# A change to a kernel

A Trainium2 kernel in raw Bass. Each change is traced through the code before it is run; then its result is given, and at the end why.

## The inputs

From the reference program:

~~~python
D_MODEL = 1024
BATCH = 1
SEQ = 512
DEPTH = 2
CHUNK = 64
EPS = 1e-6
HEAD_DIM = 64
A_HEADS = 8
A_KV_HEADS = 2
A_WINDOW = 128
A_WIN_CHUNKS = A_WINDOW // CHUNK
A_WIDTH = A_HEADS * HEAD_DIM
N_BUCKETS = 32
MAX_DISTANCE = 128
R_HEADS = 4
R_QK_DIM = 64
R_V_DIM = 128
R_WIDTH = R_HEADS * R_V_DIM
S_HEADS = 8
S_HEAD_DIM = 64
S_D_INNER = S_HEADS * S_HEAD_DIM
S_STATE = 64
S_GROUPS = 2
S_CONV = 4
S_XBC = S_D_INNER + 2 * S_GROUPS * S_STATE
D_MIX = A_WIDTH + R_WIDTH + S_D_INNER
IN_SPLITS = (A_HEADS * HEAD_DIM, A_KV_HEADS * HEAD_DIM, A_KV_HEADS * HEAD_DIM,
             R_HEADS * R_QK_DIM, R_HEADS * R_QK_DIM, R_WIDTH, R_WIDTH,
             S_D_INNER, S_XBC, S_HEADS)
D_IN = sum(IN_SPLITS)
FFN_DIM = 2816
FFN_CONV = 3
kernel_name = 'hybrid_swa_retention_ssd_convffn'
_drawn_inputs = setup_inputs
def setup_inputs(seed: int = 0) -> dict:
    key = jax.random.key(seed)
    ks = jax.random.split(key, 20)
    f32 = jnp.float32
    def nrm(k, shape, s):
        return jax.random.normal(k, shape, f32) * s
    x = nrm(ks[0], (BATCH, SEQ, D_MODEL), 1.0)
    w_in = nrm(ks[1], (DEPTH, D_MODEL, D_IN), D_MODEL ** -0.5)
    w_out = nrm(ks[2], (DEPTH, D_MIX, D_MODEL), D_MIX ** -0.5)
    norm_mix_g = 1.0 + nrm(ks[3], (DEPTH, D_MODEL), 0.02)
    norm_ffn_g = 1.0 + nrm(ks[4], (DEPTH, D_MODEL), 0.02)
    final_norm_g = 1.0 + nrm(ks[5], (D_MODEL,), 0.02)
    rel_bias = nrm(ks[6], (N_BUCKETS, A_HEADS), 0.5)
    attn_sinks = nrm(ks[7], (DEPTH, A_HEADS), 0.5)
    ret_gn_g = 1.0 + nrm(ks[8], (DEPTH, R_WIDTH), 0.02)
    ssm_conv_w = nrm(ks[9], (DEPTH, S_CONV, S_XBC), S_CONV ** -0.5)
    ssm_conv_b = nrm(ks[10], (DEPTH, S_XBC), 0.01)
    dt0 = jnp.exp(jax.random.uniform(ks[11], (DEPTH, S_HEADS), f32, math.log(1e-3), math.log(1e-1)))
    ssm_dt_bias = dt0 + jnp.log(-jnp.expm1(-dt0))
    ssm_A_log = jnp.log(jax.random.uniform(ks[12], (DEPTH, S_HEADS), f32, 1.0, 16.0))
    ssm_D = 1.0 + nrm(ks[13], (DEPTH, S_HEADS), 0.1)
    ssm_norm_g = 1.0 + nrm(ks[14], (DEPTH, S_D_INNER), 0.02)
    ffn_w_up = nrm(ks[15], (DEPTH, D_MODEL, 2 * FFN_DIM), D_MODEL ** -0.5)
    ffn_conv_w = nrm(ks[16], (DEPTH, FFN_CONV, FFN_DIM), FFN_CONV ** -0.5)
    ffn_conv_b = nrm(ks[17], (DEPTH, FFN_DIM), 0.01)
    ffn_w_down = nrm(ks[18], (DEPTH, FFN_DIM, D_MODEL), FFN_DIM ** -0.5)
    return {'x': x, 'w_in': w_in, 'w_out': w_out, 'norm_mix_g': norm_mix_g,
            'norm_ffn_g': norm_ffn_g, 'final_norm_g': final_norm_g, 'rel_bias': rel_bias,
            'attn_sinks': attn_sinks, 'ret_gn_g': ret_gn_g, 'ssm_conv_w': ssm_conv_w,
            'ssm_conv_b': ssm_conv_b, 'ssm_dt_bias': ssm_dt_bias, 'ssm_A_log': ssm_A_log,
            'ssm_D': ssm_D, 'ssm_norm_g': ssm_norm_g, 'ffn_w_up': ffn_w_up,
            'ffn_conv_w': ffn_conv_w, 'ffn_conv_b': ffn_conv_b, 'ffn_w_down': ffn_w_down}
def setup_inputs(seed=0):
    import zlib
    import numpy as np
    out = dict(_drawn_inputs(seed))
    spreads = {}
    factors = {'norm_ffn_g': 2.763,
     'final_norm_g': 19.777,
     'attn_sinks': 184.208,
     'ret_gn_g': 5.254,
     'ssm_conv_b': 5.392,
     'ssm_norm_g': 3.806,
     'ffn_conv_b': 8.0,
     'rel_bias': 2.868}
    for name, (base, spread) in spreads.items():
        noise = np.random.default_rng([zlib.crc32(name.encode()), seed]).standard_normal(out[name].shape)
        drawn = base * np.exp(spread * noise) if base else spread * noise
        out[name] = __import__('jax').numpy.asarray(drawn.astype(out[name].dtype))
    for name, factor in factors.items():
        out[name] = (out[name] * factor).astype(out[name].dtype)
    return out
~~~

## The kernel

This version passes the check below. Parts that the changes do not touch are left out, as marked.

~~~python
import math
import concourse.bass as bass
from concourse import mybir
from contextlib import ExitStack
DEPTH = 2
D, S, P = 1024, 512, 128
KD = D // P
FFN = 2816
FT = FFN // P
HALVES = ((0, 12), (12, 10))
BLK = 128
NB = S // BLK
CH = 64
NCH = S // CH
EPS = 1e-6
NEG = -1e30
TINY = 1e-30
SLOTS = 4
POOL_SQUARES = 2
FIRST_LOADS = "x0 w0 x1 x2 x3 w1 x4 x5 w2 x6 x7 w3".split()
U_CONV, U_K, U_V, U_Q, U_RK, U_RQ, U_RV = (0, 1, 2, 3, 5, 7), 4, 6, 8, 12, 14, 16
GROUP = 4
CONV_ORDER = (0, 1, 2, 5, 3, 7)
TOKEN_GROUPS = (U_RK, U_RV)
U_Z, U_RG = (20, 21, 22, 23), (24, 25, 26, 27)
N_IN = 28
U_OUT = N_IN
U_UP = [U_OUT + 24, 0]
U_DN = [U_UP[0] + 2 * HALVES[0][1], 0]
U_UP[1] = U_DN[0] + 8
U_DN[1] = U_UP[1] + 2 * HALVES[1][1]
N_UNITS = U_DN[1] + 8
N_EV = N_UNITS - 2
def unit_tiles():
    return [8] * N_IN + [4] * 24 + [8] * 24 + [12] * 8 + [8] * 20 + [10] * 8
# ... lines 36 to 59 left out
SEGS, UNIT_END, PACK_END, N_SEGS = segments()
N_PACKS = len(PACK_END)
SEG0 = 5
SCHEDULE = (
# ... lines 64 to 70 left out
def step_of(name):
    head = name.rstrip("0123456789")
    return head, int(name[len(head):]) if len(name) > len(head) else 0
BANKS = {
# ... lines 75 to 78 left out
def banks_of(name):
    if name == "FNORM":
        return BANKS["NORM"]
    return BANKS[name] if name in BANKS else BANKS.get(step_of(name)[0], ())
def bank_uses():
    count, number = [0] * 6, {}
    for name in SCHEDULE + ["FNORM"]:
        head, idx = step_of(name)
        banks = banks_of(name)
        for i, b in enumerate(banks):
            if idx == NB - 1 and (head, b) in (("SB", 1), ("RB", 5)):
                continue
            number[(name, i)] = count[b]
            count[b] += 1
    return number, count
BANK_USE, BANK_TOTAL = bank_uses()
ACT_LINKS = 5
DVE_LINKS = 86
KB = 256
OFF = {}
def lay(name, at, size):
    OFF[name] = (at, at + size)
    return at + size
# ... lines 102 to 120 left out
ARENA = _a
# ... lines 122 to 141 left out
def build(nc, a, out):
    f32, f32r = mybir.dt.float32, mybir.dt.float32r
    ALU, ACT, AX = mybir.AluOpType, mybir.ActivationFunctionType, mybir.AxisListType
    with ExitStack() as ctx:
        def sb(name, shape, dt=f32):
            return ctx.enter_context(nc.sbuf_tensor(name, shape, dt))
        def sem(name):
            return ctx.enter_context(nc.semaphore(name))
        x = sb("x", [P, KD, S])
        h_hi, h_lo = sb("h_hi", [P, KD, S], f32r), sb("h_lo", [P, KD, S], f32r)
        m_hi, m_lo = sb("m_hi", [P, 12, S], f32r), sb("m_lo", [P, 12, S], f32r)
        w_raw = sb("w_raw", [P, SLOTS, 512])
        w_hi, w_lo = sb("w_hi", [P, SLOTS, 512], f32r), sb("w_lo", [P, SLOTS, 512], f32r)
# ... lines 155 to 157 left out
        rstd, ssq = sb("rstd", [P, S]), sb("ssq", [P, S])
        sq = sb("sq", [P, 2, S])
# ... lines 160 to 163 left out
        c_all, p_all = sb("consts", [P, sum(CONSTS.values())]), sb("params", [P, sum(PARAMS.values())])
        consts, par = pieces(c_all, CONSTS), pieces(p_all, PARAMS)
        ident, ones = (consts[n] for n in ("ident", "ones"))
        dvec, sinks = (par[n].rearrange("p (l t) -> p l t", t=4) for n in ("D", "sinks"))
        dt_v, dt_e, dt_u, dt_w, dt_a = (sb(n, [P, 32]) for n in ("dt_v", "dt_e", "dt_u", "dt_w", "dt_a"))
        rstdc, vmean = sb("rstdc", [P, NB]), sb("vmean", [P, NB])
        exp_a = sb("exp_a", [P, 8])
        bias = sb("bias", [P, 4, P])
# ... lines 172 to 174 left out
        scratch = nc.dram_tensor("rel_scratch", (8, 64 * 192), f32, kind="Internal").ap()
        cum_rows = nc.dram_tensor("cum_rows", (8, S), f32, kind="Internal").ap()
        exp_rows = nc.dram_tensor("exp_rows", (8, S), f32, kind="Internal").ap()
        def ar(name, *dims):
            lo, hi = OFF[name]
            v = arena[:, lo:hi]
            if len(dims) == 1:
                return v.rearrange("p (a b) -> p a b", a=dims[0])
            if len(dims) == 2:
                return v.rearrange("p (a b c) -> p a b c", a=dims[0], b=dims[1])
            return v
# ... lines 186 to 202 left out
        relw, relh = ar("relh")[0:32, 0:8], ar("relh")[0:32, 8:]
        relt = ar("relt")[0:8, :]
        sq0 = arena[:, 4 * KB:4 * KB + KD * S].rearrange("p (o s) -> p o s", o=KD)
        yt = arena[:, 0:KD * S].rearrange("p (o s) -> p o s", o=KD)
        dense = [ctx.enter_context(nc.psum_tensor(f"dense{i}", [P, 512], f32)) for i in range(2)]
        M = [ctx.enter_context(nc.psum_tensor(f"mix{i}", [P, 512], f32)) for i in range(6)]
        raw_loaded = [sem(f"raw_loaded{i}") for i in range(SLOTS)]
        hi_ready, lo_ready = sem("w_hi_ready"), sem("w_lo_ready")
        run_done = sem("run_done")
        evac, group_evac = sem("unit_evacuated"), sem("group_unit_evacuated")
        m_ready = [sem(f"mix{i}_ready") for i in range(6)]
        m_free = [sem(f"mix{i}_free") for i in range(6)]
        x_loaded, c_loaded = [sem(f"x_loaded{o}") for o in range(KD)], sem("consts_loaded")
        p_loaded, rel_loaded = sem("params_loaded"), sem("rel_loaded")
# ... lines 217 to 219 left out
        h_hi_ready, h_lo_ready = sem("h_hi_ready"), sem("h_lo_ready")
        sq_ready, ssq_added, rstd_ready = sem("sq_ready"), sem("ssq_added"), sem("rstd_ready")
# ... lines 222 to 238 left out
        r_hi, r_lo = sem("ret_hi"), sem("ret_lo")
        f_scaled, f_conv, f_silu = sem("f_scaled"), sem("f_conv"), sem("f_silu")
        f_prod, f_hi, f_lo = sem("f_prod"), sem("f_hi"), sem("f_lo")
        relt_mm, relt_ready, rel_written = sem("relt_mm"), sem("relt_ready"), sem("rel_written")
        bias_loaded, setup_done = sem("bias_loaded"), sem("setup_done")
        y_ready, stored = sem("y_ready"), sem("stored")
        block = ctx.enter_context(nc.Block())
        def bank(b, parts):
            return M[b][:, :].rearrange("p (a c) -> p a c", a=parts)
        def ready(name, i, l):
            return l * BANK_TOTAL[banks_of(name)[i]] + BANK_USE[(name, i)] + 1
        @block.sync
        def _(sp):
            sp.dma_start(p_all[:, :], a["params"]).then_inc(p_loaded, 16)
            sp.dma_start(ar("relh")[0:32, :], a["rel"]).then_inc(rel_loaded, 16)
            for name in FIRST_LOADS:
                i = int(name[1:])
                if name[0] == "x":
                    sp.dma_start(x[:, i, :], a["xT"][i]).then_inc(x_loaded[i], 16)
                else:
                    sp.dma_start(w_raw[:, i, :], a["w"][i]).then_inc(raw_loaded[i], 16)
            sp.dma_start(wdt_raw[:, :], a["wdt"]).then_inc(wdt_loaded, 16)
            sp.dma_start(c_all[:, :], a["consts"]).then_inc(c_loaded, 16)
            def spread_bias():
                sp.wait_ge(relt_ready, 1)
                sp.dma_start(scratch.rearrange("h (q r) -> h q r", r=192)[:, :, 0:191],
                             relt.unsqueeze(1).broadcast_to([8, CH, 191])).then_inc(rel_written, 16)
            def biases():
                sp.wait_ge(rel_written, 16)
                for h in range(8):
                    t, hh = h // 2, h % 2
                    shear = scratch[h:h + 1, 63:63 + CH * 191].rearrange("o (q r) -> (o q) r", r=191)
                    sp.dma_start(bias[64 * hh:64 * hh + 64, t, :], shear[:, 0:P]).then_inc(bias_loaded, 16)
            for l in range(DEPTH):
                def weights(g0, g1):
                    with sp.Fori(g0, g1) as i:
                        for s in range(SLOTS):
                            sp.wait_ge(lo_ready, i * SLOTS + (l * N_PACKS + SLOTS + s + 1))
                            sp.dma_start(w_raw[:, s, :], a["w"][i * SLOTS + (l * N_PACKS + SLOTS + s)])\
                                .then_inc(raw_loaded[s], 16)
                def spread(n):
                    c = slice(BLK * n, BLK * n + BLK)
                    sp.dma_start(lms[:, n % 2].rearrange("p g j s -> p (g j) s"),
                                 cum_rows[:, c].unsqueeze(0).broadcast_to([P, 8, BLK])).then_inc(bc_loaded[n % 2], 16)
                    if n:
                        for g in range(2):
                            sp.dma_start(css[64 * g:64 * g + 64, n % 2],
                                         exp_rows[4 * g:4 * g + 4, c].unsqueeze(0).broadcast_to([64, 4, BLK]))\
                                .then_inc(ec_loaded[n % 2], 16)
                weights(0, 1)
                if l == 0:
                    spread_bias()
                weights(1, 2)
                if l == 0:
                    biases()
                weights(2, 5)
                sp.wait_ge(rows_done, l + 1)
                sp.wait_ge(m_free[5], ready("CM", 1, l) + 1)
                for i, rows in enumerate((cum_rows, exp_rows)):
                    for b in range(NB):
                        sp.dma_start(rows[:, BLK * b:BLK * b + BLK], crows[32 * b:32 * b + 8, i, :])\
                            .then_inc(cum_written, 16)
                sp.wait_ge(cum_written, (l + 1) * (16 * 2 * NB))
                spread(0)
                spread(1)
                weights(5, 7)
                sp.wait_ge(m_ready[4], ready("SB0", 1, l))
                sp.wait_ge(m_ready[5], ready("SB0", 2, l))
                spread(2)
                weights(7, 8)
                sp.wait_ge(m_ready[4], ready("SB1", 1, l))
                sp.wait_ge(m_ready[5], ready("SB1", 2, l))
                spread(3)
                weights(8, N_PACKS // SLOTS)
            for o in range(KD):
                sp.wait_ge(y_ready, o + 1)
                sp.dma_start(out[o], yt[:, o, :]).then_inc(stored, 16)
            sp.wait_ge(stored, 16 * KD)
        @block.gpsimd
        def _(pool):
            nc.gpsimd.memset(tok[:, :], 0.0).then_inc(lo_ready, SLOTS)
            def low(s, pack):
                pool.wait_ge(hi_ready, pack + 1)
                nc.gpsimd.tensor_tensor(w_lo[:, s, :], w_raw[:, s, :], w_hi[:, s, :].bitcast(f32),
                                        ALU.subtract).then_inc(lo_ready, 1)
            for o in range(POOL_SQUARES):
                pool.wait_ge(x_loaded[o], 16)
                nc.gpsimd.tensor_tensor(ssq[:, :] if o == 0 else sq[:, o % 2, :], x[:, o, :], x[:, o, :],
                                        ALU.mult).then_inc(pool_sq_ready, 1)
                low(o, o)
            for s in range(POOL_SQUARES, SLOTS):
                low(s, s)
            def lows(l, g0, g1):
                with pool.Fori(g0, g1) as i:
                    for s in range(SLOTS):
                        low(s, l * N_PACKS + s + i * SLOTS)
            nc.gpsimd.memset(wdt_g[:, :, :], 0.0).then_inc(wdt_zero, 1)
            pool.wait_ge(p_loaded, 16)
            pool.wait_ge(wdt_loaded, 16)
            pool.wait_ge(wdt_zero, 1)
            with pool.Fori(0, DEPTH) as l:
                nc.gpsimd.tensor_tensor(wdt_g[:, :, 0:8],
                                        wdt_raw[:, bass.ds(l * 64, 64)].rearrange("p (k h) -> p k h", h=8),
                                        par["g"][:, bass.ds(l * 2 * KD, KD)].unsqueeze(2).broadcast_to([P, KD, 8]),
                                        ALU.mult).then_inc(wdt_ready, 1)
                at = 1
                for n in range(2):
                    g = (SEGS[U_Z[2 * n + 1] + 2][-1][0] + 1) // SLOTS
                    lows(l, at, g)
                    at = g
                    pool.wait_ge(z_sq, l * 4 + 2 * n + 2)
                    nc.gpsimd.tensor_tensor(sq[:, 0, :], sq[:, 0, :], sq[:, 1, :], ALU.add).then_inc(z_sum, 1)
                lows(l, at, N_PACKS // SLOTS)
                with pool.If(l < DEPTH - 1):
                    for s in range(SLOTS):
                        low(s, l * N_PACKS + (N_PACKS + s))
        @block.scalar
        def _(act):
            links = [0]
            base = [0]
            def link(ins):
                links[0] += 1
                ins.then_inc(achain, 1)
                act.wait_ge(achain, base[0] + links[0])
            def high_tile(e, o):
                nc.scalar.activation(h_hi[:, o, :], x[:, o, :], ACT.Copy,
                                     scale=gcol(e, o)).then_inc(h_hi_ready, 1)
            def square_tile(e, o):
                if o >= 3:
                    act.wait_ge(ssq_added, e * 7 + o - 2)
                dst = ssq[:, :] if o == 0 else sq[:, o % 2, :]
                nc.scalar.activation(dst, x[:, o, :], ACT.Square).then_inc(sq_ready, 1)
            def norm_tile(e, o, l_evac):
                act.wait_ge(evac, l_evac)
                high_tile(e, o)
                square_tile(e, o)
            def rms(e, name, l):
                act.wait_ge(m_ready[1], ready(name, 0, l))
                nc.scalar.activation(rstd[:, :], M[1][:, :], ACT.Ln, scale=1.0 / D,
                                     bias=par["eps"][:, 0:1]).then_inc(m_free[1], 1)
                act.wait_ge(m_free[1], ready(name, 0, l) + 1)
                nc.scalar.activation(rstd[:, :], rstd[:, :], ACT.Exp, scale=-0.5).then_inc(rstd_ready, 1)
            def gcol(e, o):
                return par["g"][:, bass.ds(e * KD + o, 1)]
            nc.scalar.preload_act_table(ACT.Exp)
            act.wait_ge(p_loaded, 16)
            def first_square(o):
                if o >= KD - 2:
                    act.wait_ge(ssq_added, 1)
                dst = sq[:, o % 2, :] if o >= KD - 2 else sq0[:, o, :]
                nc.scalar.activation(dst, x[:, o, :], ACT.Square).then_inc(sq_ready, 1)
            for name in FIRST_LOADS:
                i = int(name[1:])
                if name[0] == "x":
                    act.wait_ge(x_loaded[i], 16)
                    high_tile(0, i)
                else:
                    act.wait_ge(raw_loaded[i], 16)
                    nc.scalar.activation(w_hi[:, i, :], w_raw[:, i, :], ACT.Copy).then_inc(hi_ready, 1)
                if i >= POOL_SQUARES and name[0] == "x":
                    first_square(i)
            act.wait_ge(c_loaded, 16 * N_CONST_LOADS)
            with act.Fori(0, DEPTH) as l:
                base[0] = l * ACT_LINKS
                links[0] = 0
                packs = [SLOTS]
                def hi_pack(slot, group, free):
                    act.wait_ge(raw_loaded[slot], (l * (N_PACKS // SLOTS) + group + 1) * 16)
                    act.wait_ge(run_done, l * N_SEGS + (SEG0 + free))
                    nc.scalar.activation(w_hi[:, slot, :], w_raw[:, slot, :], ACT.Copy).then_inc(hi_ready, 1)
                def hi_to(last):
                    while packs[0] <= last:
                        p = packs[0]
                        hi_pack(p % SLOTS, p // SLOTS, PACK_END[p - SLOTS])
                        packs[0] += 1
                def conv_silu(n):
                    t = U_CONV.index(n)
                    dst = bcT[:, t, :] if t < 2 else xs[:, t - 2, :]
                    act.wait_ge(conv_summed, l * 6 + CONV_ORDER.index(n) + 1)
                    nc.scalar.activation(dst, dst, ACT.Silu).then_inc(conv_done, 1)
                def split_from(dst, src, done):
                    nc.scalar.activation(dst, src, ACT.Copy).then_inc(done, 1)
                for name in SCHEDULE:
                    step, n = step_of(name)
                    if step == "NORM":
                        rms(0, name, l)
                    elif step == "G":
                        hi_to(SLOTS + n)
                    elif step in ("GQ", "GV"):
                        hi_to(2 * (U_RK if step == "GQ" else U_RV) + SLOTS + n)
                    elif step in ("LQ", "LV"):
                        if n == GROUP - 1:
# ... lines 431 to 435 left out
                    elif step == "D":
                        awaited = n in U_CONV + U_Z + U_RG or n >= U_OUT + 16
                        hi_to(SEGS[n][-1][0] + 2)
                        if awaited:
# ... lines 440 to 444 left out
                        elif n in U_Z:
                            t = U_Z.index(n)
                            act.wait_ge(evac, unit)
                            zt = pad[:, n % 2, 3:3 + S]
                            nc.scalar.activation(zt, zt, ACT.Silu).then_inc(z_silu, 1)
                        elif n in U_RG:
                            t = U_RG.index(n)
# ... lines 452 to 549 left out
                for half, (g0, ng) in enumerate(HALVES):
# ... lines 551 to 573 left out
                    for n in range(U_DN[half], U_DN[half] + 8):
                        hi_to(SEGS[n][-1][0] + 2)
                        if half == 1 and n < U_DN[1] + KD - 1:
                            norm_tile(l * 2 + 2, n - U_DN[1], l * N_EV + n + 1)
                act.wait_ge(evac, l * N_EV + (N_UNITS - 1) + 1)
                square_tile(l * 2 + 2, KD - 1)
                with act.If(l < DEPTH - 1):
# ... lines 581 to 585 left out
        def _(dve):
            V = nc.vector
            links = [0]
            base = [0]
            def link(ins):
                links[0] += 1
                ins.then_inc(dchain, 1)
                dve.wait_ge(dchain, base[0] + links[0])
            def gcol(e, o):
                return par["g"][:, bass.ds(e * KD + o, 1)]
            for i in range(6):
                V.memset(rstd[:, i:i + 1], 0.0).then_inc(m_free[i], 1)
            V.memset(rstd[:, 6:7], 0.0).then_inc(evac, 2)
            V.memset(rstd[:, 7:8], 0.0).then_inc(sq_ready, POOL_SQUARES)
            for i in range(2):
                link(V.memset(pad[:, i, 0:3], 0.0))
            dve.wait_ge(relt_mm, 1)
            V.tensor_copy(relt, dense[0][0:8, 0:191]).then_inc(relt_ready, 1)
            dve.wait_ge(p_loaded, 16)
            def low_tile(e, o):
                dve.wait_ge(h_hi_ready, e * 8 + o + 1)
                V.scalar_tensor_tensor(h_lo[:, o, :], x[:, o, :], gcol(e, o), h_hi[:, o, :].bitcast(f32),
                                       ALU.mult, ALU.subtract).then_inc(h_lo_ready, 1)
            def sum_tile(e, o):
                dve.wait_ge(sq_ready, e * 8 + o + 1)
                if o > 1:
                    dve.wait_ge(ssq_added, e * 7 + o - 1)
                V.tensor_tensor(ssq[:, :], ssq[:, :], sq[:, o % 2, :], ALU.add).then_inc(ssq_added, 1)
            def norm_tile(e, o):
                low_tile(e, o)
                if o:
                    sum_tile(e, o)
            def first_sum(o):
                if o < POOL_SQUARES:
                    dve.wait_ge(pool_sq_ready, o + 1)
                dve.wait_ge(sq_ready, o + 1)
                if o > 1:
                    dve.wait_ge(ssq_added, o - 1)
                src = sq[:, o % 2, :] if o < POOL_SQUARES else sq0[:, o, :]
                V.tensor_tensor(ssq[:, :], ssq[:, :], src, ALU.add).then_inc(ssq_added, 1)
            for o in range(KD):
                low_tile(0, o)
                if o > 2:
                    first_sum(o - 2)
            dve.wait_ge(c_loaded, 16 * N_CONST_LOADS)
            link(V.tensor_copy(ones_r[:, :], ones[:, :]))
            with dve.Fori(0, DEPTH) as l:
                base[0] = l * DVE_LINKS
                links[0] = 3
                for o in (KD - 2, KD - 1):
                    sum_tile(l * 2, o)
                def lo_from(dst, src, hi, done):
                    V.tensor_tensor(dst, src, hi.bitcast(f32), ALU.subtract).then_inc(done, 1)
                def conv(n):
                    t = U_CONV.index(n)
                    dst = bcT[:, t, :] if t < 2 else xs[:, t - 2, :]
                    taps = par["sconv"]
                    i = CONV_ORDER.index(n) % 2
                    link(V.tensor_scalar(dst, pad[:, i, 3:3 + S], taps[:, bass.ds(l * 30 + t * 5 + 3, 1)],
                                         taps[:, bass.ds(l * 30 + t * 5 + 4, 1)], ALU.mult, ALU.add))
                    for k in (2, 1, 0):
                        ins = V.scalar_tensor_tensor(
                            dst, pad[:, i, k:k + S], taps[:, bass.ds(l * 30 + t * 5 + k, 1)],
                            dst, ALU.mult, ALU.add)
                        if k:
                            link(ins)
                    ins.then_inc(conv_summed, 1)
                token_banks = (M[2], M[3], dense[0], dense[1])
                V.memset(ak[:, 0:CH], 0.0)
                V.memset(av[:, 0:CH], 0.0)
                for name in SCHEDULE:
                    step, n = step_of(name)
                    if step == "U":
                        if n == 0:
                            dve.wait_ge(rstd_ready, l * 2 + 1)
                        dve.wait_ge(run_done, l * N_SEGS + (SEG0 + UNIT_END[n]))
                        row = pad[:, CONV_ORDER.index(n) % 2, 3:3 + S]
                        if n < 2:
                            V.tensor_tensor(row, dense[n][:, :], rstd[:, :], ALU.mult).then_inc(evac, 1)
                            dve.wait_ge(evac, l * N_EV + n + 3)
                        else:
                            V.tensor_tensor(row, M[n][:, :], rstd[:, :], ALU.mult).then_inc(group_evac, 1)
                            dve.wait_ge(group_evac, l * 2 + n - 1)
                        conv(n)
                    elif step == "D":
                        dve.wait_ge(run_done, l * N_SEGS + (SEG0 + UNIT_END[n]))
                        d = dense[n % 2]
                        row = pad[:, n % 2, 3:3 + S]
# ... lines 674 to 684 left out
                        if n >= N_IN:
                            o = (n - N_IN) % 8
                            V.tensor_tensor(x[:, o, :], d[:, :], x[:, o, :], ALU.add).then_inc(evac, 1)
                            if n > N_IN + 16:
                                norm_tile(l * 2 + 1, o - 1)
# ... lines 690 to 742 left out
                            V.tensor_tensor(cbm[:, g], bank(2 + g, NB), consts["causal"][:, :].unsqueeze(1)
                                            .broadcast_to([P, NB, P]), ALU.mult).then_inc(m_free[2 + g], 1)
                    elif step == "SA":
                        def heads(t, at):
                            return t[:, at:at + 8].unsqueeze(2).broadcast_to([P, 8, 64])
# ... lines 748 to 841 left out
                            if c == 0:
                                dve.wait_ge(a_hi, l * 8 + 2 * n + 2)
                            V.tensor_tensor(m_lo[:, 4:8, at:at + CH], src,
                                            m_hi[:, 4:8, at:at + CH].bitcast(f32), ALU.subtract)\
                                .then_inc(m_free[av_bank] if c else a_lo, 1)
                    elif step == "QE":
                        if n:
                            dve.wait_ge(rot_done, l * 4 + n)
                        dve.wait_ge(run_done, l * N_SEGS + (SEG0 + UNIT_END[U_RK + n]))
                        src = token_banks[n][:, :].rearrange("p (h d) -> p h d", h=8)
                        dst = qk[:, n, :].rearrange("p (h d) -> p h d", h=8)
                        tmp = rot[:, :].rearrange("p (h d) -> p h d", h=8)
                        cos, sin = (consts[c].rearrange("p (b d) -> p b d", b=NB)[:, n, :].unsqueeze(1)
# ... lines 855 to 859 left out
                        V.scalar_tensor_tensor(tmp[:, :, 32:64], src[:, :, 0:32], rstdc[:, n:n + 1],
                                               sin[:, :, 32:64].broadcast_to([P, 8, 32]),
                                               ALU.mult, ALU.mult).then_inc(evac, 1)
                        dve.wait_ge(evac, l * N_EV + U_RK + n + 1)
                        V.tensor_tensor(qk[:, n, :], qk[:, n, :], rot[:, :], ALU.add).then_inc(rot_done, 1)
                    elif step == "VE":
                        if n:
                            dve.wait_ge(evac, l * N_EV + U_RV + n)
                        dve.wait_ge(run_done, l * N_SEGS + (SEG0 + UNIT_END[U_RV + n]))
                        src = token_banks[n][:, :].rearrange("p (h d) -> p h d", h=4)
                        link(V.tensor_reduce(vmean[:, :], src, AX.X, ALU.add))
                        link(V.tensor_scalar(vmean[:, :], vmean[:, :], rstdc[:, n:n + 1], 1.0 / P, ALU.mult, ALU.mult))
                        V.scalar_tensor_tensor(vtok[:, n], src, rstdc[:, n:n + 1],
                                               vmean[:, :].unsqueeze(2).broadcast_to([P, 4, P]),
                                               ALU.mult, ALU.subtract).then_inc(evac, 1)
                    elif step == "RA":
                        dec = consts["decin"][:, :].rearrange("p (t j s) -> p t j s", t=2, j=2)
# ... lines 877 to 917 left out
                for half, (g0, ng) in enumerate(HALVES):
                    k0 = links[0]
                    e0 = UNIT_END[U_UP[half] - 1]
                    with dve.Fori(0, ng) as i:
# ... lines 922 to 932 left out
                        V.scalar_tensor_tensor(fy, fpad[:, 0:S], par["fconv"][:, bass.ds(fi * 4, 1)],
                                               fy, ALU.mult, ALU.add).then_inc(f_conv, 1)
                        dve.wait_ge(run_done, l * N_SEGS + (SEG0 + e0 + 4) + i * 4)
                        V.tensor_tensor(fb, dense[1][:, :], rstd[:, :], ALU.mult).then_inc(evac, 1)
                        dve.wait_ge(evac, l * N_EV + (U_UP[half] + 2) + i * 2)
                        dve.wait_ge(f_silu, fi + 1)
                        V.tensor_tensor(fg, fs, fb, ALU.mult).then_inc(f_prod, 1)
                        dve.wait_ge(f_prod, fi + 1)
                        dve.wait_ge(f_hi, fi + 1)
                        V.tensor_tensor(m_lo[:, bass.ds(i, 1), :], fg.unsqueeze(1),
                                        m_hi[:, bass.ds(i, 1), :].bitcast(f32), ALU.subtract).then_inc(f_lo, 1)
                    links[0] = k0 + ng
                    for n in range(U_DN[half], U_DN[half] + 8):
                        o = n - U_DN[half]
                        dve.wait_ge(run_done, l * N_SEGS + (SEG0 + UNIT_END[n]))
                        V.tensor_tensor(x[:, o, :], dense[n % 2][:, :], x[:, o, :], ALU.add).then_inc(evac, 1)
                        if half == 1 and o:
                            low_tile(l * 2 + 2, o - 1)
                        if half == 1 and 1 < o < KD - 1:
                            sum_tile(l * 2 + 2, o - 1)
                with dve.If(l < DEPTH - 1):
                    low_tile(l * 2 + 2, KD - 1)
                assert links[0] == 3 + DVE_LINKS, links
            dve.wait_ge(rstd_ready, 2 * DEPTH + 1)
            for o in range(KD):
                V.scalar_tensor_tensor(yt[:, o, :], x[:, o, :], par["g"][:, 2 * DEPTH * KD + o:2 * DEPTH * KD + o + 1],
                                       rstd[:, :], ALU.mult, ALU.mult).then_inc(y_ready, 1)
        @block.tensor
        def _(pe):
            T = nc.tensor
            def mm(dst, lhsT, rhs, start=True, stop=True):
                return T.matmul(dst, lhsT, rhs, start=start, stop=stop)
            pe.wait_ge(rel_loaded, 16)
            mm(dense[0][0:8, 0:191], relw, relh).then_inc(relt_mm, 1)
            mm(dense[1][0:8, 0:8], relw, relw).then_inc(run_done, SEG0)
            pe.wait_ge(relt_ready, 1)
            def last_run(d, run, src_hi, src_lo, wait_for_tile):
                slot, pack, t0, k0, m = run
                pe.wait_ge(hi_ready, pack + 1)
                hi = [w_hi[:, slot, P * (t0 + j):P * (t0 + j) + P] for j in range(m)]
                lo = [w_lo[:, slot, P * (t0 + j):P * (t0 + j) + P] for j in range(m)]
                for j in range(m - 1):
                    wait_for_tile(k0 + j)
                    mm(d, hi[j], src_hi(k0 + j), start=k0 + j == 0, stop=False)
                    mm(d, hi[j], src_lo(k0 + j), start=False, stop=False)
                pe.wait_ge(lo_ready, pack + 1 + SLOTS)
                for j in range(m - 1):
                    mm(d, lo[j], src_hi(k0 + j), start=False, stop=False)
                wait_for_tile(k0 + m - 1)
                mm(d, hi[-1], src_hi(k0 + m - 1), start=False, stop=False)
                mm(d, lo[-1], src_hi(k0 + m - 1), start=False, stop=False)
                mm(d, hi[-1], src_lo(k0 + m - 1), start=False, stop=True).then_inc(run_done, 1)
            def unit(bankno, number, runs, src_hi, src_lo, wait_for_tile=None):
                pe.wait_ge(evac, number + 1)
                d = dense[bankno][:, :]
                last = runs[-1][3] + runs[-1][4] - 1
                for slot, pack, t0, k0, m in runs:
                    if wait_for_tile is not None and k0 + m - 1 == last and m > 1:
                        last_run(d, runs[-1], src_hi, src_lo, wait_for_tile)
                        continue
                    pe.wait_ge(hi_ready, pack + 1)
                    for j in range(m):
                        w = w_hi[:, slot, P * (t0 + j):P * (t0 + j) + P]
# ... lines 996 to 1005 left out
                    ins.then_inc(run_done, 1)
            def h_tile(event):
                def wait(k):
                    pe.wait_ge(h_hi_ready, event * 8 + k + 1)
                    pe.wait_ge(h_lo_ready, event * 8 + k + 1)
                return wait
            h_src = (lambda k: h_hi[:, k, :], lambda k: h_lo[:, k, :])
            def m_src(t0):
                return (lambda k: m_hi[:, t0 + k, :], lambda k: m_lo[:, t0 + k, :])
            def norm(e, name, l):
                pe.wait_ge(c_loaded, 16 * N_CONST_LOADS)
                pe.wait_ge(ssq_added, e * 7 + 7)
                take(name, 0, l)
                mm(M[1][:, :], ones[:, :], ssq[:, :]).then_inc(m_ready[1], 1)
            def take(name, i, l):
                pe.wait_ge(m_free[banks_of(name)[i]], ready(name, i, l))
            with pe.Fori(0, DEPTH) as l:
                def dense_unit(n, src, wait_for_tile=None):
                    runs = [(p % SLOTS, l * N_PACKS + p, t0, k0, m) for p, t0, k0, m in SEGS[n]]
                    unit(n % 2, l * N_EV + n - 2, runs, *src, wait_for_tile)
                token_banks = (M[2], M[3], dense[0], dense[1])
                group_banks = (dense[0], dense[1], M[2], M[3])
                def group_mm(u, k, low, start=False, stop=False):
                    w = (w_lo if low else w_hi)[:, k % SLOTS, P * u:P * u + P]
                    d = group_banks[u][:, :]
                    ins = mm(d, w, h_hi[:, k, :], start, stop)
                    return ins if low else mm(d, w, h_lo[:, k, :], False, False)
                def group_pack(k):
                    h_tile(l * 2)(k)
                    pe.wait_ge(hi_ready, l * N_PACKS + k + 1)
                    for u in range(GROUP):
                        if k == 0 and u < 2:
                            pe.wait_ge(evac, l * N_EV + u + 1)
                        elif k == 0:
                            pe.wait_ge(m_free[u], l * BANK_TOTAL[u] + 1)
                        group_mm(u, k, False, start=k == 0)
                    pe.wait_ge(lo_ready, l * N_PACKS + k + 1 + SLOTS)
                    for u in range(GROUP):
                        ins = group_mm(u, k, True)
                    ins.then_inc(run_done, 1)
                def group_high(u):
                    for k in range(SLOTS, KD):
                        h_tile(l * 2)(k)
                        pe.wait_ge(hi_ready, l * N_PACKS + k + 1)
                        group_mm(u, k, False)
                def group_low(u):
                    for k in range(SLOTS, KD):
                        pe.wait_ge(lo_ready, l * N_PACKS + k + 1 + SLOTS)
                        ins = group_mm(u, k, True, stop=k == KD - 1)
                    ins.then_inc(run_done, 1)
                def group_last(u):
                    for k in range(SLOTS, KD):
                        group_mm(u, k, False)
                        group_mm(u, k, True, stop=k == KD - 1).then_inc(run_done, 1)
                def token_mm(t, k, low, start=False, stop=False):
                    w = (w_lo if low else w_hi)[:, k % SLOTS, :]
                    c = slice(BLK * t, BLK * t + BLK)
                    d = token_banks[t][:, :]
                    ins = mm(d, h_hi[:, k, c], w, start, stop)
                    return ins if low else mm(d, h_lo[:, k, c], w, False, False)
                def token_pack(u, k):
                    pe.wait_ge(hi_ready, l * N_PACKS + 2 * u + k + 1)
                    for t in range(NB):
                        if k == 0 and u == U_RK and t < 2:
                            take("AT0", t, l)
                        elif k == 0:
                            pe.wait_ge(evac, l * N_EV + u + t + 1 - GROUP)
                        token_mm(t, k, False, start=k == 0)
                    pe.wait_ge(lo_ready, l * N_PACKS + 2 * u + k + 1 + SLOTS)
                    for t in range(NB):
                        ins = token_mm(t, k, True)
                    ins.then_inc(run_done, 1)
# ... lines 1078 to 1090 left out
                def ret_tile(k):
                    pe.wait_ge(r_lo, l * 4 + k + 1)
# ... lines 1093 to 1297 left out
                    def up(u, i):
                        runs = [(2 * u + s, l * N_PACKS + (p0 + 2 * u + s) + i * 4, 0, 4 * s, 4) for s in range(2)]
                        unit(u, l * N_EV + (U_UP[half] - 2 + u) + i * 2, runs, *h_src,
                             h_tile(l * 2 + 1) if half == 0 and u == 0 else None)
                    def g_tile(k):
                        if k in (0, ng - 1):
                            pe.wait_ge(f_lo, l * FT + (g0 + ng - 1 + (k > 0)))
# ... lines 1305 to 1315 left out
            take("NORM", 0, DEPTH)
            pe.wait_ge(ssq_added, DEPTH * 14 + KD - 3)
            mm(M[1][:, :], ones[:, :], ssq[:, :], True, False)
            for o in (KD - 2, KD - 1):
                pe.wait_ge(sq_ready, DEPTH * 16 + o + 1)
                ins = mm(M[1][:, :], ones[:, :], sq[:, o % 2, :], False, o == KD - 1)
            ins.then_inc(m_ready[1], 1)
CONSTS = {"ident": P, "ones": P, "sel": 8, "causal": P, "cos": 64 * NB, "sin": 64 * NB,
          "decin": 4 * P, "qdec": 2 * P, "kdec": 4, "gch": 2}
PARAMS = {"g": (2 * DEPTH + 1) * KD, "sconv": DEPTH * 30, "sng": DEPTH * 4, "gng": DEPTH * 4,
          "fconv": DEPTH * FT * 4, "D": DEPTH * 4, "sinks": DEPTH * 4, "dtb": DEPTH * 8, "alog": DEPTH * 8, "eps": 1}
N_CONST_LOADS = 1
def pieces(tile, widths):
    at, views = 0, {}
    for n, w in widths.items():
        views[n] = tile[:, at:at + w]
        at += w
    return views
def constants():
# ... lines 1335 to 1342 left out
    ang = np.tile(ang.astype(np.float64), (2, 1)).reshape(64, NB, P).transpose(2, 1, 0)
# ... lines 1344 to 1348 left out
    scale = 64 ** -0.5
# ... lines 1350 to 1359 left out
    rel = np.arange(-127, 64)
# ... lines 1361 to 1379 left out
    def unit(w, out_cols):
        tiles.extend(w[P * k:P * k + P][:, out_cols] for k in range(w.shape[0] // P))
# ... lines 1382 to 1400 left out
    tiles.extend(np.zeros((P, P), np.float32) for _ in range(4 * SLOTS))
    t = np.stack(tiles).reshape(-1, 4, P, P)
    return np.ascontiguousarray(t.transpose(0, 2, 1, 3)).reshape(-1, P, 512)
def lay_out(i):
    import numpy as np
    def arr(n):
        return np.asarray(i[n])
    def by_feature(v):
        return np.ascontiguousarray(v.reshape(v.shape[0], -1, P).transpose(2, 0, 1)).reshape(P, -1)
# ... lines 1410 to 1428 left out
    for n, v in (("dtb", "ssm_dt_bias"), ("alog", "ssm_A_log")):
        p[n] = np.tile(arr(v).reshape(1, -1), (P, 1))
# ... lines 1431 to 1433 left out
def kernel(**inputs):
# ... lines 1435 to 1440 left out
    a = {n: nc.dram_tensor("in_" + n, v.shape, f32, kind="ExternalInput").ap() for n, v in arrays.items()}
    out = nc.dram_tensor("out_y", (KD, P, S), f32, kind="ExternalOutput").ap()
# ... lines 1443 to 1447 left out
~~~

## The check

Each version is built for the chip and then run in the instruction-level simulator with its race detector on. The run must end, and the outputs must be finite and agree with the reference within bounds. A version can fail by a data race, a semaphore race, a deadlock, NaN or inf, wrong values, a read of memory that it has not written, or a refusal by the build. The simulator fills memory that was never written with NaN and refuses most reads of bytes that still belong to an earlier tile.

## Change 1, to the kernel above

~~~diff
--- before.py
+++ after.py
@@ -17,7 +17,8 @@
 TINY = 1e-30
 SLOTS = 4
 POOL_SQUARES = 2
-FIRST_LOADS = "x0 w0 x1 x2 x3 w1 x4 x5 w2 x6 x7 w3".split()
+FIRST_LOADS = "x0 w0 x1 w1 x2 x3 w2 x4 x5 w3 x6 x7".split()
+WARM = 6
 U_CONV, U_K, U_V, U_Q, U_RK, U_RQ, U_RV = (0, 1, 2, 3, 5, 7), 4, 6, 8, 12, 14, 16
 GROUP = 4
 CONV_ORDER = (0, 1, 2, 5, 3, 7)
@@ -242,6 +243,8 @@
         relt_mm, relt_ready, rel_written = sem("relt_mm"), sem("relt_ready"), sem("rel_written")
         bias_loaded, setup_done = sem("bias_loaded"), sem("setup_done")
         y_ready, stored = sem("y_ready"), sem("stored")
+        g_loaded, late_loaded, zeroed = sem("g_loaded"), sem("late_consts_loaded"), sem("zeroed")
+        root_ready = sem("root_ready")
         block = ctx.enter_context(nc.Block())
         def bank(b, parts):
             return M[b][:, :].rearrange("p (a c) -> p a c", a=parts)
@@ -249,16 +252,12 @@
             return l * BANK_TOTAL[banks_of(name)[i]] + BANK_USE[(name, i)] + 1
         @block.sync
         def _(sp):
-            sp.dma_start(p_all[:, :], a["params"]).then_inc(p_loaded, 16)
-            sp.dma_start(ar("relh")[0:32, :], a["rel"]).then_inc(rel_loaded, 16)
-            for name in FIRST_LOADS:
-                i = int(name[1:])
-                if name[0] == "x":
-                    sp.dma_start(x[:, i, :], a["xT"][i]).then_inc(x_loaded[i], 16)
-                else:
-                    sp.dma_start(w_raw[:, i, :], a["w"][i]).then_inc(raw_loaded[i], 16)
+            sp.dma_start(x[:, 0, :], a["xT"][0]).then_inc(x_loaded[0], 16)
+            sp.dma_start(p_all[:, 0:G_COLS], a["params"][:, 0:G_COLS]).then_inc(g_loaded, 16)
+            for i in range(1, KD):
+                sp.dma_start(x[:, i, :], a["xT"][i]).then_inc(x_loaded[i], 16)
             sp.dma_start(wdt_raw[:, :], a["wdt"]).then_inc(wdt_loaded, 16)
-            sp.dma_start(c_all[:, :], a["consts"]).then_inc(c_loaded, 16)
+            sp.dma_start(c_all[:, 0:EARLY], a["consts"][:, 0:EARLY]).then_inc(c_loaded, 16)
             def spread_bias():
                 sp.wait_ge(relt_ready, 1)
                 sp.dma_start(scratch.rearrange("h (q r) -> h q r", r=192)[:, :, 0:191],
@@ -287,6 +286,7 @@
                                 .then_inc(ec_loaded[n % 2], 16)
                 weights(0, 1)
                 if l == 0:
+                    sp.dma_start(c_all[:, EARLY:], a["consts"][:, EARLY:]).then_inc(late_loaded, 16)
                     spread_bias()
                 weights(1, 2)
                 if l == 0:
@@ -316,6 +316,7 @@
             sp.wait_ge(stored, 16 * KD)
         @block.gpsimd
         def _(pool):
+            nc.gpsimd.memset(m_hi[:, 0, :].bitcast(f32), 0.0).then_inc(zeroed, 1)
             nc.gpsimd.memset(tok[:, :], 0.0).then_inc(lo_ready, SLOTS)
             def low(s, pack):
                 pool.wait_ge(hi_ready, pack + 1)
@@ -333,7 +334,7 @@
                     for s in range(SLOTS):
                         low(s, l * N_PACKS + s + i * SLOTS)
             nc.gpsimd.memset(wdt_g[:, :, :], 0.0).then_inc(wdt_zero, 1)
-            pool.wait_ge(p_loaded, 16)
+            pool.wait_ge(g_loaded, 16)
             pool.wait_ge(wdt_loaded, 16)
             pool.wait_ge(wdt_zero, 1)
             with pool.Fori(0, DEPTH) as l:
@@ -380,8 +381,13 @@
                 nc.scalar.activation(rstd[:, :], rstd[:, :], ACT.Exp, scale=-0.5).then_inc(rstd_ready, 1)
             def gcol(e, o):
                 return par["g"][:, bass.ds(e * KD + o, 1)]
-            nc.scalar.preload_act_table(ACT.Exp)
-            act.wait_ge(p_loaded, 16)
+            act.dma_start(w_raw[:, 0, :], a["w"][0]).then_inc(raw_loaded[0], 16)
+            act.dma_start(ar("relh")[0:32, :], a["rel"]).then_inc(rel_loaded, 16)
+            for i in range(1, SLOTS):
+                act.dma_start(w_raw[:, i, :], a["w"][i]).then_inc(raw_loaded[i], 16)
+            act.dma_start(p_all[:, G_COLS:], a["params"][:, G_COLS:]).then_inc(p_loaded, 16)
+            nc.scalar.preload_act_table(ACT.Silu)
+            act.wait_ge(g_loaded, 16)
             def first_square(o):
                 if o >= KD - 2:
                     act.wait_ge(ssq_added, 1)
@@ -397,7 +403,7 @@
                     nc.scalar.activation(w_hi[:, i, :], w_raw[:, i, :], ACT.Copy).then_inc(hi_ready, 1)
                 if i >= POOL_SQUARES and name[0] == "x":
                     first_square(i)
-            act.wait_ge(c_loaded, 16 * N_CONST_LOADS)
+            act.wait_ge(p_loaded, 16)
             with act.Fori(0, DEPTH) as l:
                 base[0] = l * ACT_LINKS
                 links[0] = 0
@@ -421,7 +427,10 @@
                 for name in SCHEDULE:
                     step, n = step_of(name)
                     if step == "NORM":
-                        rms(0, name, l)
+                        act.wait_ge(m_ready[1], ready(name, 0, l))
+                        nc.scalar.activation(rstd[:, :], M[1][:, :], ACT.Sqrt, scale=1.0 / D,
+                                             bias=par["eps"][:, 0:1]).then_inc(m_free[1], 1)
+                        nc.scalar.preload_act_table(ACT.Silu)
                     elif step == "G":
                         hi_to(SLOTS + n)
                     elif step in ("GQ", "GV"):
@@ -593,15 +602,14 @@
                 dve.wait_ge(dchain, base[0] + links[0])
             def gcol(e, o):
                 return par["g"][:, bass.ds(e * KD + o, 1)]
-            for i in range(6):
+            for i in (1, 2, 3, 5):
                 V.memset(rstd[:, i:i + 1], 0.0).then_inc(m_free[i], 1)
+            V.memset(rstd[:, 8:9], 0.0).then_inc(run_done, SEG0)
             V.memset(rstd[:, 6:7], 0.0).then_inc(evac, 2)
             V.memset(rstd[:, 7:8], 0.0).then_inc(sq_ready, POOL_SQUARES)
             for i in range(2):
                 link(V.memset(pad[:, i, 0:3], 0.0))
-            dve.wait_ge(relt_mm, 1)
-            V.tensor_copy(relt, dense[0][0:8, 0:191]).then_inc(relt_ready, 1)
-            dve.wait_ge(p_loaded, 16)
+            dve.wait_ge(g_loaded, 16)
             def low_tile(e, o):
                 dve.wait_ge(h_hi_ready, e * 8 + o + 1)
                 V.scalar_tensor_tensor(h_lo[:, o, :], x[:, o, :], gcol(e, o), h_hi[:, o, :].bitcast(f32),
@@ -621,19 +629,28 @@
                 dve.wait_ge(sq_ready, o + 1)
                 if o > 1:
                     dve.wait_ge(ssq_added, o - 1)
-                src = sq[:, o % 2, :] if o < POOL_SQUARES else sq0[:, o, :]
-                V.tensor_tensor(ssq[:, :], ssq[:, :], src, ALU.add).then_inc(ssq_added, 1)
+                src = sq[:, o % 2, :] if o < POOL_SQUARES or o >= KD - 2 else sq0[:, o, :]
+                V.tensor_tensor(ssq[:, :] if o == KD - 1 else M[0][:, :],
+                                ssq[:, :] if o == 1 else M[0][:, :], src, ALU.add).then_inc(ssq_added, 1)
             for o in range(KD):
                 low_tile(0, o)
+                if o == 0:
+                    dve.wait_ge(relt_mm, 1)
+                    V.tensor_copy(relt, M[4][0:8, 0:191]).then_inc(relt_ready, 1)
+                    dve.wait_ge(relt_ready, 1)
+                    V.memset(vmean[:, 3:4], 0.0).then_inc(m_free[4], 1)
                 if o > 2:
                     first_sum(o - 2)
+            for o in (KD - 2, KD - 1):
+                first_sum(o)
+            dve.wait_ge(ssq_added, KD - 1)
+            V.memset(vmean[:, 0:1], 0.0).then_inc(m_free[0], 1)
             dve.wait_ge(c_loaded, 16 * N_CONST_LOADS)
             link(V.tensor_copy(ones_r[:, :], ones[:, :]))
+            dve.wait_ge(p_loaded, 16)
             with dve.Fori(0, DEPTH) as l:
                 base[0] = l * DVE_LINKS
                 links[0] = 3
-                for o in (KD - 2, KD - 1):
-                    sum_tile(l * 2, o)
                 def lo_from(dst, src, hi, done):
                     V.tensor_tensor(dst, src, hi.bitcast(f32), ALU.subtract).then_inc(done, 1)
                 def conv(n):
@@ -657,6 +674,8 @@
                     step, n = step_of(name)
                     if step == "U":
                         if n == 0:
+                            dve.wait_ge(m_free[1], ready("NORM", 0, l) + 1)
+                            V.reciprocal(rstd[:, :], rstd[:, :]).then_inc(rstd_ready, 1)
                             dve.wait_ge(rstd_ready, l * 2 + 1)
                         dve.wait_ge(run_done, l * N_SEGS + (SEG0 + UNIT_END[n]))
                         row = pad[:, CONV_ORDER.index(n) % 2, 3:3 + S]
@@ -845,6 +864,8 @@
                                             m_hi[:, 4:8, at:at + CH].bitcast(f32), ALU.subtract)\
                                 .then_inc(m_free[av_bank] if c else a_lo, 1)
                     elif step == "QE":
+                        if n == 0:
+                            dve.wait_ge(late_loaded, 16)
                         if n:
                             dve.wait_ge(rot_done, l * 4 + n)
                         dve.wait_ge(run_done, l * N_SEGS + (SEG0 + UNIT_END[U_RK + n]))
@@ -952,6 +973,8 @@
                             sum_tile(l * 2 + 2, o - 1)
                 with dve.If(l < DEPTH - 1):
                     low_tile(l * 2 + 2, KD - 1)
+                    for o in (KD - 2, KD - 1):
+                        sum_tile(l * 2 + 2, o)
                 assert links[0] == 3 + DVE_LINKS, links
             dve.wait_ge(rstd_ready, 2 * DEPTH + 1)
             for o in range(KD):
@@ -962,10 +985,11 @@
             T = nc.tensor
             def mm(dst, lhsT, rhs, start=True, stop=True):
                 return T.matmul(dst, lhsT, rhs, start=start, stop=stop)
+            pe.wait_ge(zeroed, 1)
+            for _ in range(WARM):
+                mm(M[5][:, :], m_hi[:, 0, 0:P], m_hi[:, 0, :])
             pe.wait_ge(rel_loaded, 16)
-            mm(dense[0][0:8, 0:191], relw, relh).then_inc(relt_mm, 1)
-            mm(dense[1][0:8, 0:8], relw, relw).then_inc(run_done, SEG0)
-            pe.wait_ge(relt_ready, 1)
+            mm(M[4][0:8, 0:191], relw, relh).then_inc(relt_mm, 1)
             def last_run(d, run, src_hi, src_lo, wait_for_tile):
                 slot, pack, t0, k0, m = run
                 pe.wait_ge(hi_ready, pack + 1)
@@ -1030,15 +1054,27 @@
                     d = group_banks[u][:, :]
                     ins = mm(d, w, h_hi[:, k, :], start, stop)
                     return ins if low else mm(d, w, h_lo[:, k, :], False, False)
+                def first_pack():
+                    pe.wait_ge(h_hi_ready, l * 16 + 1)
+                    pe.wait_ge(hi_ready, l * N_PACKS + 1)
+                    w = [w_hi[:, 0, P * u:P * u + P] for u in range(GROUP)]
+                    for u in range(GROUP):
+                        if u < 2:
+                            pe.wait_ge(evac, l * N_EV + u + 1)
+                        else:
+                            pe.wait_ge(m_free[u], l * BANK_TOTAL[u] + 1)
+                        mm(group_banks[u][:, :], w[u], h_hi[:, 0, :], True, False)
+                    pe.wait_ge(h_lo_ready, l * 16 + 1)
+                    for u in range(GROUP):
+                        mm(group_banks[u][:, :], w[u], h_lo[:, 0, :], False, False)
                 def group_pack(k):
-                    h_tile(l * 2)(k)
-                    pe.wait_ge(hi_ready, l * N_PACKS + k + 1)
-                    for u in range(GROUP):
-                        if k == 0 and u < 2:
-                            pe.wait_ge(evac, l * N_EV + u + 1)
-                        elif k == 0:
-                            pe.wait_ge(m_free[u], l * BANK_TOTAL[u] + 1)
-                        group_mm(u, k, False, start=k == 0)
+                    if k == 0:
+                        first_pack()
+                    else:
+                        h_tile(l * 2)(k)
+                        pe.wait_ge(hi_ready, l * N_PACKS + k + 1)
+                        for u in range(GROUP):
+                            group_mm(u, k, False)
                     pe.wait_ge(lo_ready, l * N_PACKS + k + 1 + SLOTS)
                     for u in range(GROUP):
                         ins = group_mm(u, k, True)
@@ -1325,6 +1361,8 @@
 PARAMS = {"g": (2 * DEPTH + 1) * KD, "sconv": DEPTH * 30, "sng": DEPTH * 4, "gng": DEPTH * 4,
           "fconv": DEPTH * FT * 4, "D": DEPTH * 4, "sinks": DEPTH * 4, "dtb": DEPTH * 8, "alog": DEPTH * 8, "eps": 1}
 N_CONST_LOADS = 1
+G_COLS = PARAMS["g"]
+EARLY = sum(CONSTS[n] for n in ("ident", "ones", "sel", "causal"))
 def pieces(tile, widths):
     at, views = 0, {}
     for n, w in widths.items():
~~~

### Trace

1. The hunks in order.
 - Constants: `FIRST_LOADS` is reordered and `WARM = 6` is added.
 - Semaphores: `g_loaded`, `late_loaded`, `zeroed` and the unused `root_ready` are new.
 - SP: loads x, the g columns, wdt and the early consts. The late consts follow `weights(0, 1)`.
 - Pool: memsets `m_hi[:, 0, :]`, and waits `g_loaded` instead of `p_loaded`.
 - ACT: issues the DMAs for w0..w3, rel and the remaining params. The `c_loaded` wait is gone and a `p_loaded` wait is added. NORM becomes Sqrt only.
 - DVE prologue: `m_free` for banks 1, 2, 3, 5 by memset, `run_done` += 5, relt taken from M[4], first sums kept in M[0], `m_free[4]` and `m_free[0]` later.
 - DVE loop: reciprocal at U0, `late_loaded` at QE0, sums 6 and 7 moved into the closing `If`.
 - PE: warm matmuls into M[5], relt into M[4], no `relt_ready` wait, `first_pack`.
 - Tail: `G_COLS`, `EARLY`.

2. Split parameter load. `g` is first in `PARAMS`, with width (2*2+1)*8 = 40 = `G_COLS`. Both `gcol` and the final `2 * DEPTH * KD + o` (32..39) stay inside it. Pool reads only `par["g"]`, after `g_loaded`. ACT reads `par["eps"]` after `p_loaded`, and DVE's `sconv` taps come after its own `p_loaded`. The two DMAs write disjoint columns. Closed.

3. Split consts. `EARLY` = ident, ones, sel, causal = 128+128+8+128 = 392, the first four entries. `ones_r` and `norm` wait `c_loaded`. Could ACT now read consts unordered? Its NORM waits `m_ready[1]`, incremented by a PE matmul behind PE's `c_loaded` wait, which orders early consts for what follows. Late consts are cos, sin, decin, qdec, kdec, gch. DVE waits `late_loaded` at QE0 before the cos/sin read. The printed `decin` read is in RA on the same queue. The reads of kdec, qdec and gch are in omitted lines; retention data must pass QE through `rot_done` first, but the reads themselves are not shown.

4. Deadlock in the new start? ACT issues its DMAs with no wait, so `raw_loaded`, `rel_loaded` and `p_loaded` need nothing else. PE waits `zeroed` (Pool's first instruction), then `rel_loaded`. DVE does `low_tile(0, 0)` (h_hi_ready 1), waits `relt_mm`, copies, and waits `relt_ready` before giving `m_free[4]`. ACT runs x0 w0 x1 w1 x2 x3 w2 x4 x5 w3 x6 x7. `hi_ready` still rises in pack order 0, 1, 2, 3, as Pool's `low` expects. `first_square(6)` waits `ssq_added` 1, which DVE gives after `low_tile(0, 3)`, needing only x3. No cycle.

5. First sums by hand.
 - Pool puts square 0 in `ssq` and square 1 in `sq[:, 1]`. DVE sum 1 waits `pool_sq_ready` 2 and writes M[0] = ssq + sq1.
 - Sums 2..5 read `sq0` and M[0], each after `ssq_added` o-1, so every read after write is waited for.
 - Sum 6 reads `sq[:, 0]`, written by ACT; sum 7 reads `sq[:, 1]`, overwritten only after `ssq_added` 1, when sum 1 had finished reading. Sum 7 writes `ssq` after count 6.
 - `sq_ready` is 2 from the memset plus six squares = 8, as sum 7 demands.
 Each add has one PSUM input, within the Trainium skill's PSUM page limit for VectorE, and writes fp32. `m_free[0]` follows `ssq_added` 7, so a PE `take` of bank 0 cannot overlap.

6. Bank counts. Banks 1, 2, 3, 5 get one increment by memset, 4 after the relt copy and 0 after the sums: one each, as before. `ready(...)` still matches. The warm matmuls write M[5] with DVE's `m_free[5]` possibly already given. A later user of M[5] is PE itself first, and the skill's TensorE page states matmuls complete in program order; readers wait on its later `m_ready`. Closed.

7. `run_done` now has DVE and PE increments. Can PE's stand in for DVE's 5? DVE memsets `run_done` before `evac` += 2. PE's first increment is in `group_pack(0)`, after `first_pack` waits `evac` >= 1, on a strict FIFO engine's later instruction. So the 5 is in before any PE increment.

8. dense[0] and dense[1] no longer hold relt, hence the dropped `relt_ready` wait on PE; M[4] is guarded by `m_free[4]`. relh is read by PE after `rel_loaded`, and relt is read by SP after `relt_ready`. The arena places of relh and relt are in omitted lines, but unchanged; `sq0` writes for o = 2..5 could overlap the relt work in time before too.

9. `first_pack` at l = 0: h_hi_ready 1, hi_ready 1, evac 1 and 2, m_free[2] and [3] >= 1, four start matmuls in four banks, then h_lo_ready 1 and four `h_lo` adds. At l = 1: 16+1 equals event 2*8+0+1. The low part follows after `lo_ready`. For k > 0 no start flag is set. The products are the same as before.

10. The NORM change. ACT writes sqrt(ssq/D + eps) and increments `m_free[1]`. DVE waits `ready + 1`, takes the reciprocal, increments `rstd_ready` and waits l*2+1. The eps is inside the root, so the result is the same rsqrt. Could DVE's wait on `rstd_ready` starve U0? The reciprocal stands ahead of DVE's `run_done` wait, so it does not wait for U0's last `run_done`. The FFN norm still gives l*2+2 from ACT, ordered later through `ssq_added` and `m_ready[1]`. DVE's memset of `rstd[:, 8:9]` precedes the DVE sums that lead to Sqrt. An omitted ACT read of `rstd` relying on its own queue cannot be ruled on.

11. Sums 6 and 7. At l = 0 the prologue gives 7. The FFN norm takes it to 14, `1 < o < KD - 1` adds five (19), and the `If` adds two (21), meeting norm e = 2's 2*7+7. At l = 1 the `If` is skipped: 28+5 = 33 = `DEPTH * 14 + KD - 3`. ACT's `square_tile(e, 7)` waits e*7+5, reached beforehand. Links are still 3 before the loop.

12. Warm operands. `m_hi[:, 0, :].bitcast(f32)` is zeroed by Pool, then read as f32r by PE after `zeroed`; shapes 128x128 and 128x512 fit one bank. Is a zero written under an f32 view legal for an f32r matmul? Other printed f32r operands are written under f32r. Zero is exact in either format, but the Trainium skill does not say whether the build tracks the producer's dtype. A refusal is possible, not shown. Later writers of m_hi tile 0 are in omitted lines, and mixer outputs depend on PE results issued after the warm matmuls.

13. Weighing. Every printed count and ownership closes. The riskiest new access is the running sum in M[0], closed by `dve.wait_ge(ssq_added, KD - 1)` before `m_free[0]`. Remaining doubts are the f32 view of the memset and omitted readers of late consts. The forecast is a pass.

Verdict before the run: it passes the check (chance of passing: 77 in 100).

### Result

The version passed the check. It also gave the right result on a Trainium2 chip.

## Why change 1 passed

A near version failed with a data race:

~~~text
RaceCondition: Single-core race (core 0)
WRITE(rstd) without proper synchronization with prior op WRITE(rstd) which is DVE instruction #27, but this WRITE is only synchronized with DVE instructions through #26.
Prior Instruction I-2289 : DVE Memset wait:S[ssq_added]>=7 out=[dt.float32@rstd_set:[[512, 128], [1, 1]]] mode=Const constant=0  update:S[mix0_free]++1
Current Instruction I-752 : ACT Activation wait:S[mix1_ready]>=R[Activation_tmp_749] out=[dt.float32@rstd_set:[[512, 128], [1, 512]]] in=[dt.float32@mix1_set:[[512, 128], [1, 512]], dt.float32@params_set+340:[[341, 128], [1, 1]], 0.0009765625, 0] func=ActivationFunctionType.Sqrt  update:S[mix1_free]++1
~~~

From that version to this one:

~~~diff
--- before.py
+++ after.py
@@ -639,5 +639,5 @@
                     V.tensor_copy(relt, M[4][0:8, 0:191]).then_inc(relt_ready, 1)
                     dve.wait_ge(relt_ready, 1)
-                    V.memset(rstd[:, 4:5], 0.0).then_inc(m_free[4], 1)
+                    V.memset(vmean[:, 3:4], 0.0).then_inc(m_free[4], 1)
                 if o > 2:
                     first_sum(o - 2)
@@ -645,5 +645,5 @@
                 first_sum(o)
             dve.wait_ge(ssq_added, KD - 1)
-            V.memset(rstd[:, 0:1], 0.0).then_inc(m_free[0], 1)
+            V.memset(vmean[:, 0:1], 0.0).then_inc(m_free[0], 1)
             dve.wait_ge(c_loaded, 16 * N_CONST_LOADS)
             link(V.tensor_copy(ones_r[:, :], ones[:, :]))
~~~

The easiest place to break is the late release of bank 0. After `dve.wait_ge(ssq_added, KD - 1)` DVE runs a dummy memset that only increments `m_free[0]`. ACT's first Sqrt writes all of `rstd` after `m_ready[1]`. PE's `norm` gives that after `ssq_added` reaches 7 and bank 1 is taken. Neither waits for `m_free[0]`, so nothing orders this memset before the Sqrt.

In the near version the memset wrote `rstd[:, 0:1]`. The message names exactly this pair: a Memset waiting `ssq_added` >= 7 and updating `mix0_free`, and the Sqrt into `rstd`. By count the last sum is DVE instruction 26 and the memset is 27, which fits "only synchronized with DVE instructions through #26".

Here `V.memset(vmean[:, 0:1], 0.0)` writes a tile whose printed later accesses are DVE's own. The next one, in VE, comes behind the linked `ones_r` copy and its `dchain` wait. The earlier `rstd` memsets precede sum 7 on the FIFO vector queue. In the kernel before the change all six bank releases stood there too, which protected them.

The deciding rule comes from the message: a write needs order with a prior write of the same bytes. A zero landing late would destroy a root before the reciprocal; that effect was not run.

The trace in hindsight. The forecast was right. Steps 5 and 11 carried it with correct counts, but the `vmean` dummy write was never examined; step 10 cleared only `rstd[:, 8:9]`, and step 13 named M[0] as riskiest.

Step 4 is false at "needing only x3": `first_sum(1)` also needs `pool_sq_ready` 2, with Pool's second square behind `low(0, 0)` and `hi_ready` 1, and DVE also passes `relt_mm` first. No cycle results. Step 5 is false at "Each add has one PSUM input": sum 1 reads `ssq` and `sq`, both SBUF, and has none. Step 8 is loose at "dense[0] and dense[1] no longer hold relt": before the change only dense[0] held relt, while dense[1] took the dummy product that raised `run_done`. The dropped wait is still sound.

The pass settles that the build accepts the zeroed `m_hi` view of step 12, and that the checker found no fault in the left-out readers of steps 3, 8 and 10.

To carry over. When a dummy write that only carries a semaphore increment is moved later on its queue, check that its target bytes are not written by another engine whose wait is met by an earlier instruction of that queue.
